# A change to a kernel

A Trainium2 kernel in Tile for eight cores. Each change is traced through the code before it is run; then its result is given, and at the end why.

## The inputs

From the reference program:

~~~python
D_MODEL = 1024
BATCH = 1
SEQ = 2048
DEPTH = 1
CTX_LEN = 256
GRID_W = 64
W_CONV = D_MODEL
W_LRU = D_MODEL
LRU_BLOCKS = 8
LRU_BW = W_LRU // LRU_BLOCKS
CONV_A_WIDTH = 3
CONV_B_WIDTH = 4
LRU_C = 8.0
RMS_EPS = 1e-6
PROJ_WIDTHS = (W_CONV, W_CONV, W_CONV, W_CONV, W_LRU, W_LRU, D_MODEL, D_MODEL)
SPLIT_POINTS = tuple(int(v) for v in np.cumsum(PROJ_WIDTHS)[:-1])
D_IN = int(sum(PROJ_WIDTHS))
kernel_name = "hybrid_shortconv_rglru_dit_block"
_drawn_inputs = setup_float32
def setup_float32(seed: int = 0) -> dict:
    key = jax.random.key(0)
    ks = jax.random.split(key, 20)
    f32 = jnp.float32
    nrm = lambda k, shape, s: jax.random.normal(k, shape, f32) * s
    x = nrm(ks[0], (BATCH, SEQ, D_MODEL), 1.0)
    c = nrm(ks[1], (BATCH, D_MODEL), 1.0)
    ctx = nrm(ks[2], (BATCH, CTX_LEN, D_MODEL), 1.0)
    c_ctx = nrm(ks[3], (D_MODEL,), 1.0)
    w_ada = nrm(ks[4], (DEPTH, D_MODEL, 3 * D_MODEL), D_MODEL ** -0.5)
    b_ada = nrm(ks[5], (DEPTH, 3 * D_MODEL), 0.02)
    norm_g = 1.0 + nrm(ks[6], (DEPTH, D_MODEL), 0.05)
    w_in = nrm(ks[7], (DEPTH, D_MODEL, D_IN), D_MODEL ** -0.5)
    conv3_w = nrm(ks[8], (DEPTH, CONV_A_WIDTH, W_CONV), CONV_A_WIDTH ** -0.5)
    conv4_w = nrm(ks[9], (DEPTH, CONV_B_WIDTH, W_LRU), CONV_B_WIDTH ** -0.5)
    conv4_b = nrm(ks[10], (DEPTH, W_LRU), 0.02)
    lru_wr = nrm(ks[11], (DEPTH, 2, LRU_BLOCKS, LRU_BW, LRU_BW), LRU_BW ** -0.5)
    lru_br = nrm(ks[12], (DEPTH, 2, W_LRU), 0.02)
    lru_wi = nrm(ks[13], (DEPTH, 2, LRU_BLOCKS, LRU_BW, LRU_BW), LRU_BW ** -0.5)
    lru_bi = nrm(ks[14], (DEPTH, 2, W_LRU), 0.02)
    a_pow = jax.random.uniform(ks[15], (DEPTH, 2, W_LRU), f32, 0.9, 0.999)
    base = a_pow ** (1.0 / LRU_C)
    lru_lambda = jnp.log(base) - jnp.log1p(-base)
    w_out_a = nrm(ks[16], (DEPTH, W_CONV, D_MODEL), W_CONV ** -0.5)
    w_out_b = nrm(ks[17], (DEPTH, W_LRU, D_MODEL), W_LRU ** -0.5)
    w_o = nrm(ks[18], (DEPTH, D_MODEL, D_MODEL), D_MODEL ** -0.5)
    final_g = 1.0 + nrm(ks[19], (D_MODEL,), 0.05)
    return {"x": x, "c": c, "ctx": ctx, "c_ctx": c_ctx, "w_ada": w_ada, "b_ada": b_ada,
            "norm_g": norm_g, "w_in": w_in, "conv3_w": conv3_w, "conv4_w": conv4_w,
            "conv4_b": conv4_b, "lru_wr": lru_wr, "lru_br": lru_br, "lru_wi": lru_wi,
            "lru_bi": lru_bi, "lru_lambda": lru_lambda, "w_out_a": w_out_a,
            "w_out_b": w_out_b, "w_o": w_o, "final_g": final_g}
def setup_float32(seed=0):
    import zlib
    import numpy as np
    out = dict(_drawn_inputs(seed))
    spreads = {}
    factors = {'ctx': 10.762, 'lru_br': 26.868, 'lru_bi': 8.0}
    for name, (base, spread) in spreads.items():
        noise = np.random.default_rng([zlib.crc32(name.encode()), seed]).standard_normal(out[name].shape)
        drawn = base * np.exp(spread * noise) if base else spread * noise
        out[name] = __import__('jax').numpy.asarray(drawn.astype(out[name].dtype))
    for name, factor in factors.items():
        out[name] = (out[name] * factor).astype(out[name].dtype)
    return out
def setup_inputs():
    return {k: jnp.asarray(v).astype(jnp.bfloat16) for k, v in setup_float32(0).items()}
~~~

## The kernel

This version passes the check below. Lines that stand in the diff are not repeated here, as marked.

~~~python
from concourse import bass, mybir
from concourse.masks import make_identity
F32 = mybir.dt.float32
BF16 = mybir.dt.bfloat16
AF = mybir.ActivationFunctionType
OP = mybir.AluOpType
NCORES = 8
GROUPS = [list(range(NCORES))]
AXES = ("core_a", "core_b", "hbm")
P = 128
# ... lines 11 to 16 stand in the diff
        "x": (None, AXES, None),
        "w_ada": (None, None, AXES),
        "b_ada": (None, AXES),
    }
# ... lines 21 to 64 stand in the diff
            SP.dma_start(out=w[:], in_=src[:, :, col:col + 512])
# ... lines 66 to 391 stand in the diff
~~~

## The check

Each version is built for the chip and then run in the instruction-level simulator with its race detector on. The run must end, and the outputs must be finite and agree with the reference within bounds. A version can fail by a data race, a semaphore race, a deadlock, NaN or inf, wrong values, a read of memory that it has not written, or a refusal by the build. The simulator fills memory that was never written with NaN and refuses most reads of bytes that still belong to an earlier tile. Tile gives a tile its slot at its first write; tiles of one tag take their slots in the order in which the code first writes them, while other ready work may be reordered; a deadlock over slots is found when the kernel is built.

## Change 1, to the kernel above

~~~diff
--- before.py
+++ after.py
@@ -11,6 +11,7 @@
 T = 256
 KB = 8
 D = 1024
+NT = 2304
 EPS = 1e-6
 def input_shard_spec():
     return {
@@ -21,44 +22,53 @@
 def kernel(tc, ins, outs):
     nc = tc.nc
     out = outs[0]
-    pid = nc.partition_id()
     ds = bass.ds
     V, S, G, PE, SP = nc.vector, nc.scalar, nc.gpsimd, nc.tensor, nc.sync
+    pid = nc.partition_id()
+    def after(inst, dep):
+        tc.add_manual_dep(
+            inst.ins, dep.ins.name,
+            mybir.DependencyInfo(mybir.DependencyClass.Sync, mybir.DependencyReason.DATA),
+            reason="bulk load behind the exchange",
+        )
     with (
         tc.sbuf_pool(name="const", bufs=1) as cp,
-        tc.sbuf_pool(name="wts", bufs=9) as wp,
-        tc.sbuf_pool(name="b4", bufs=14) as bp,
-        tc.psum_pool(name="ps", bufs=8) as pp,
+        tc.sbuf_pool(name="wts", bufs=8) as wp,
+        tc.sbuf_pool(name="b4", bufs=11) as bp,
+        tc.psum_pool(name="ps", bufs=5) as pp,
+        tc.psum_pool(name="pg", bufs=3) as pgp,
     ):
         def psum(dtype=F32):
             n = 512 if dtype == F32 else 1024
             return pp.tile([P, n], dtype, name="ps", tag="ps")
+        def gpsum(dtype=F32):
+            n = 512 if dtype == F32 else 1024
+            return pgp.tile([P, n], dtype, name="pg", tag="pg")
         crow = cp.tile([16, P], BF16, name="crow")
         SP.dma_start(out=crow[0:8, :], in_=ins["c"][:, :].rearrange("o (k p) -> (o k) p", p=P))
-        SP.dma_start(out=crow[8:16, :], in_=ins["c_ctx"][:].rearrange("(k p) -> k p", p=P))
+        S.dma_start(out=crow[8:16, :], in_=ins["c_ctx"][:].rearrange("(k p) -> k p", p=P))
         wada = cp.tile([P, KB, 384], BF16, name="wada")
-        SP.dma_start(out=wada[:], in_=ins["w_ada"][0].rearrange("(k p) n -> p k n", p=P))
+        wsrc_ada = ins["w_ada"][0].rearrange("(k p) n -> p k n", p=P)
         xt = cp.tile([P, 2, D], BF16, name="xt")
-        SP.dma_start(out=xt[:], in_=ins["x"][0].rearrange("(t p) d -> p t d", p=P))
+        xsrc = ins["x"][0].rearrange("(t p) d -> p t d", p=P)
+        SP.dma_start(out=wada[:, 0:4], in_=wsrc_ada[:, 0:4])
+        SP.dma_start(out=xt[:, 0], in_=xsrc[:, 0])
+        SP.dma_start(out=wada[:, 4:8], in_=wsrc_ada[:, 4:8])
+        SP.dma_start(out=xt[:, 1], in_=xsrc[:, 1])
         bada = cp.tile([1, 384], BF16, name="bada")
         S.dma_start(out=bada[:], in_=ins["b_ada"][:, :])
         rows = cp.tile([120, P], BF16, name="rows")
-        r0 = 0
-        for nm, pat in (
-            ("norm_g", "o (b p) -> (o b) p"),
-            ("conv3_w", "o t (b p) -> (o t b) p"),
-            ("conv4_w", "o t (b p) -> (o t b) p"),
-            ("conv4_b", "o (b p) -> (o b) p"),
-            ("lru_br", "o t (b p) -> (o t b) p"),
-            ("lru_bi", "o t (b p) -> (o t b) p"),
-            ("lru_lambda", "o t (b p) -> (o t b) p"),
+        for nm, pat, r0, eng in (
+            ("norm_g", "o (b p) -> (o b) p", 0, S),
+            ("lru_lambda", "o t (b p) -> (o t b) p", 104, S),
+            ("conv3_w", "o t (b p) -> (o t b) p", 8, G),
+            ("conv4_w", "o t (b p) -> (o t b) p", 32, G),
+            ("conv4_b", "o (b p) -> (o b) p", 64, G),
+            ("lru_br", "o t (b p) -> (o t b) p", 72, G),
+            ("lru_bi", "o t (b p) -> (o t b) p", 88, G),
         ):
             src = ins[nm][tuple(slice(None) for _ in ins[nm].shape)].rearrange(pat, p=P)
-            n = src.shape[0]
-            S.dma_start(out=rows[r0:r0 + n, :], in_=src)
-            r0 += n
-        ct = bp.tile([P, 2, D], BF16, name="ct", tag="b4")
-        SP.dma_start(out=ct[:], in_=ins["ctx"][0].rearrange("(t p) d -> p t d", p=P))
+            eng.dma_start(out=rows[r0:r0 + src.shape[0], :], in_=src)
         w_in = ins["w_in"][0].rearrange("(k p) n -> p k n", p=P)
         def load_w(src, col):
             w = wp.tile([P, KB, 512], BF16, name="w", tag="w")
@@ -66,326 +76,294 @@
             return w
         def load_chunk(c):
             return [load_w(w_in, c * D + h * 512) for h in range(2)]
-        w_u = load_chunk(4)
-        wown = cp.tile([P, KB, P], BF16, name="wown")
-        SP.dma_start(out=wown[:], in_=w_in[:, :, ds(pid * P + 4 * D, P)])
-        lw = {}
-        lwo = {}
-        for nm in ("lru_wr", "lru_wi"):
-            t = cp.tile([P, 2, KB, P], BF16, name=nm)
-            SP.dma_start(out=t[:], in_=ins[nm][0].rearrange("d n k j -> k d n j"))
-            lw[nm] = t
-            t = cp.tile([P, 2, P], BF16, name=nm + "o")
-            SP.dma_start(
-                out=t[:],
-                in_=ins[nm][0][:, ds(pid, 1), :, :].rearrange("d n k j -> k (d n) j"),
-            )
-            lwo[nm] = t
-        fg = cp.tile([P, D], BF16, name="fg")
-        S.dma_start(out=fg[:], in_=ins["final_g"][:].unsqueeze(0).partition_broadcast(P) if False else ins["final_g"][:].rearrange("(o d) -> o d", o=1).to_broadcast([P, D]))
+        w_u, late = [], []
+        for h in range(2):
+            w = wp.tile([P, KB, 512], BF16, name="w", tag="w")
+            for q in range(2):
+                c0 = 4 * D + h * 512 + q * 256
+                dm = SP.dma_start(out=w[:, :, q * 256:(q + 1) * 256], in_=w_in[:, :, c0:c0 + 256])
+                if h == 1:
+                    late.append(dm)
+            w_u.append(w)
         ident = cp.tile([P, P], BF16, name="ident")
         make_identity(nc, ident[:])
         id16 = cp.tile([16, 16], F32, name="id16")
         V.tensor_copy(id16[:], ident[0:16, 0:16])
+        onesb = cp.tile([1, 2], BF16, name="onesb")
+        V.memset(onesb[:], 1.0)
+        epst = cp.tile([P, 1], F32, name="epst")
+        V.memset(epst[:], EPS)
+        nhalf = cp.tile([P, 2], F32, name="nhalf")
+        V.memset(nhalf[:], -0.5)
+        ss = cp.tile([P, 4], F32, name="ss")
+        V.memset(ss[:], 0.0)
+        zz = cp.tile([P, 512], BF16, name="zz")
+        V.memset(zz[:], 0.0)
+        pw = gpsum()
+        for _ in range(10):
+            PE.matmul(pw[:], lhsT=zz[:, 0:P], rhs=zz[:], start=True, stop=True)
+        ada = cp.tile([16, 384], F32, name="ada")
+        ux = cp.tile([P, NCORES, T], BF16, name="ux")
+        yl = cp.tile([P, NCORES, T], BF16, name="yl")
+        with tc.collective(replica_groups=GROUPS, shared_outs=[ada[:], ux[:], yl[:]], sems=3) as cc:
+            pc = psum(BF16)
+            PE.transpose(pc[:, 0:16], crow[:], ident[0:16, 0:16])
+            ec = cp.tile([P, 16], F32, name="ec")
+            S.activation(ec[:], pc[:, 0:16], AF.Exp, scale=-1.0)
+            V.tensor_scalar(ec[:], ec[:], 1.0, None, OP.add)
+            V.reciprocal(ec[:], ec[:])
+            sc = cp.tile([P, 2, KB], BF16, name="sc")
+            V.tensor_tensor(sc[:].rearrange("p a k -> p (a k)"), pc[:, 0:16], ec[:], OP.mult)
+            pa = psum()
+            for k in range(KB):
+                PE.matmul(pa[0:2, 0:384], lhsT=sc[:, :, k], rhs=wada[:, k, :], start=(k == 0), stop=False)
+            PE.matmul(pa[0:2, 0:384], lhsT=onesb[:], rhs=bada[:], start=False, stop=True)
+            ada1 = cp.tile([2, 384], F32, name="ada1")
+            with tc.high_priority():
+                gate_inst = V.tensor_copy(ada1[:], pa[0:2, 0:384])
+                inc = cc.remote_dma_broadcast_einops(ada[:], ada1[:], remote_sem=cc.sems[0], repeat="R p f -> S (R p) f")
+            cc.wait_inc(cc.sems[0], inc, acquire=[ada[:]])
+            for dm in late:
+                after(dm, gate_inst)
+            ct = bp.tile([P, 2, D], BF16, name="ct", tag="b4")
+            SP.dma_start(out=ct[:], in_=ins["ctx"][0].rearrange("(t p) d -> p t d", p=P))
+            lwo = {}
+            for nm in ("lru_wr", "lru_wi"):
+                t = cp.tile([P, 2, P], BF16, name=nm + "o")
+                SP.dma_start(out=t[:], in_=ins[nm][0][:, ds(pid, 1), :, :].rearrange("d n k j -> k (d n) j"))
+                lwo[nm] = t
+            w_next = {2: load_chunk(2)}
+            fg = cp.tile([P, D], BF16, name="fg")
+            sq = cp.tile([P, D], BF16, name="sq")
+            sqv = cp.tile([P, D], BF16, name="sqv")
+            def norm_T(src, col, nm, ps_f):
+                xn = bp.tile([P, 2, D], BF16, name="xn" + nm, tag="b4")
+                pts = [ps_f(BF16), ps_f(BF16)]
+                for t in range(2):
+                    s1 = ss[:, col + t:col + t + 1]
+                    if t == 0:
+                        S.activation(sq[:], src[:, t, :], AF.Square, accum_out=s1)
+                    else:
+                        V.scalar_tensor_tensor(sqv[:], src[:, t, :], 1.0, src[:, t, :], OP.mult, OP.mult, accum_out=s1)
+                    rs = cp.tile([P, 1], F32, name=f"rs{nm}{t}")
+                    G.tensor_scalar(rs[:], s1, 1.0 / D, EPS, OP.mult, OP.add)
+                    G.tensor_tensor(rs[:], rs[:], nhalf[:, 0:1], OP.pow)
+                    V.tensor_scalar(xn[:, t, :], src[:, t, :], rs[:], None, OP.mult)
+                    for kk in range(KB):
+                        o = ((kk % 4) * 2 + t) * P
+                        PE.transpose(pts[kk // 4][:, o:o + P], xn[:, t, kk * P:(kk + 1) * P], ident[:])
+                return pts
+            ptx = norm_T(xt, 0, "x", psum)
+            prow = gpsum(BF16)
+            PE.transpose(prow[:, 0:120], rows[:], ident[0:120, 0:120])
+            NG, C3, C4, CB4, BR, BI, LAM, HBR, HBI, M4, C3H = 0, 1, 4, 8, 9, 11, 13, 15, 17, 19, 21
+            vec = cp.tile([P, 24, KB], F32, name="vec")
+            V.tensor_copy(vec[:, 0:15, :].rearrange("p g b -> p (g b)"), prow[:, 0:120])
+            pad = psum()
+            for j in range(3):
+                PE.matmul(pad[:, 16 * j:16 * j + 16], lhsT=ada[:, j * P:(j + 1) * P], rhs=id16[:], start=True, stop=True)
+            adT = cp.tile([P, 24, 2], F32, name="adT")
+            hs = cp.tile([P, 2, KB], F32, name="hs")
+            with tc.high_priority():
+                V.tensor_copy(adT[:].rearrange("p (r j) w -> p r j w", j=3), pad[:, 0:48].rearrange("p (j r w) -> p r j w", j=3, w=2))
+                for w in range(2):
+                    V.scalar_tensor_tensor(hs[:, w, :], adT[:, 8:16, w], 1.0, vec[:, NG, :], OP.add, OP.mult)
+            def modulate(pts, w, nm):
+                h = bp.tile([P, KB, T], BF16, name="h" + nm, tag="b4")
+                for k in range(KB):
+                    src = pts[k // 4][:, (k % 4) * T:(k % 4 + 1) * T]
+                    if k % 2 == 0:
+                        V.tensor_scalar(h[:, k, :], src, hs[:, w, k:k + 1], adT[:, k, w:w + 1], OP.mult, OP.add)
+                    else:
+                        S.activation(h[:, k, :], src, AF.Identity, scale=hs[:, w, k:k + 1], bias=adT[:, k, w:w + 1])
+                return h
+            with tc.high_priority():
+                hT = modulate(ptx, 0, "x")
+            V.tensor_scalar(vec[:, HBR:HBR + 4, :], vec[:, BR:BR + 4, :], 0.5, None, OP.mult)
+            V.tensor_scalar(vec[:, C3H:C3H + 3, :], vec[:, C3:C3 + 3, :], 0.5, None, OP.mult)
+            sp = cp.tile([P, 2, 2, KB], F32, name="sp")
+            lam = vec[:, LAM:LAM + 2, :]
+            V.tensor_scalar(sp[:, 1], lam, -1.0, None, OP.mult)
+            V.tensor_tensor(sp[:, 0], lam, sp[:, 1], OP.min)
+            S.activation(sp[:, 0], sp[:, 0], AF.Exp)
+            S.activation(sp[:, 0], sp[:, 0], AF.Ln, bias=1.0)
+            V.scalar_tensor_tensor(sp[:, 1], sp[:, 1], 0.0, sp[:, 0], OP.max, OP.add)
+            V.tensor_scalar(vec[:, M4:M4 + 2, :], sp[:, 1], -4.0, None, OP.mult)
+            own = cp.tile([P, 24], F32, name="own")
+            V.tensor_copy(own[:], vec[:, :, ds(pid, 1)].rearrange("p g o -> p (g o)"))
+            def chunk_mm(ws, rhs):
+                for pr in range(4):
+                    ps = psum()
+                    w = ws[pr // 2]
+                    for b in range(2):
+                        m = ((pr % 2) * 2 + b) * P
+                        for k in range(KB):
+                            PE.matmul(ps[:, b * T:(b + 1) * T], lhsT=w[:, k, m:m + P], rhs=rhs[:, k, :], start=(k == 0), stop=(k == KB - 1))
+                    yield slice(pr * 512, (pr + 1) * 512), ps
+            def vcol(g, b):
+                return vec[:, g, b:b + 1]
+            def ocol(g):
+                return own[:, g:g + 1]
+            u = bp.tile([P, KB * T], BF16, name="u", tag="b4")
+            for sl, ps in chunk_mm(w_u, hT):
+                with tc.high_priority():
+                    S.activation(u[:, sl], ps[:], AF.Copy)
+            with tc.high_priority():
+                inc = cc.remote_dma_broadcast_einops(
+                    ux[:], u[:].rearrange("p (s t) -> p s t", t=T), remote_sem=cc.sems[1], rearrange="R p S t -> S p R t")
+            cc.wait_inc(cc.sems[1], inc, acquire=[ux[:]])
+            wown = cp.tile([P, KB, P], BF16, name="wown")
+            SP.dma_start(out=wown[:], in_=w_in[:, :, ds(pid * P + 4 * D, P)])
+            ptc = norm_T(ct, 2, "c", gpsum)
+            hcT = modulate(ptc, 1, "c")
+            pcx = gpsum()
+            for k in range(KB):
+                PE.matmul(pcx[:, 0:T], lhsT=wown[:, k, :], rhs=hcT[:, k, :], start=(k == 0), stop=(k == KB - 1))
+            uc = cp.tile([P, T], BF16, name="uc")
+            V.tensor_copy(uc[:], pcx[:, 0:T])
+            gcs = bp.tile([P, KB * T], BF16, name="gcs", tag="b4")
+            for sl, ps in chunk_mm(w_next[2], hT):
+                with tc.high_priority():
+                    S.activation(gcs[:, sl], ps[:], AF.Copy)
+            lru_cm = tc.sbuf_pool(name="lru", bufs=1)
+            lp = lru_cm.__enter__()
+            xc = lp.tile([P, NT], BF16, name="xc")
+            V.tensor_scalar(xc[:, 0:T], uc[:], ocol(C4 + 2), ocol(CB4), OP.mult, OP.add)
+            for j, d in ((0, -2), (1, -1), (3, 1)):
+                lo, hi = max(0, -d), T - max(0, d)
+                V.scalar_tensor_tensor(xc[:, lo:hi], uc[:, lo + d:hi + d], ocol(C4 + j), xc[:, lo:hi], OP.mult, OP.add)
+            av = [lp.tile([P, NT], F32, name=f"a{d}") for d in range(2)]
+            ti = [lp.tile([P, NT], BF16, name=f"ti{d}") for d in range(2)]
+            uxr = ux[:].rearrange("p r (g c) -> p (r g) c", c=64)
+            xcr = xc[:, T:NT].rearrange("p (g c) -> p g c", c=64)
+            for lo_, hi_ in ((0, 256), (256, 768), (768, 1280), (1280, 1792), (1792, 2304)):
+                n = hi_ - lo_
+                if lo_ > 0:
+                    g0, g1 = (lo_ - T) // 64, (hi_ - T) // 64
+                    V.tensor_scalar(xcr[:, g0:g1], uxr[:, g0:g1], ocol(C4 + 2), ocol(CB4), OP.mult, OP.add)
+                    for j, d in ((0, -2), (1, -1), (3, 1)):
+                        lo, hi = max(0, -d), 64 - max(0, d)
+                        V.scalar_tensor_tensor(xcr[:, g0:g1, lo:hi], uxr[:, g0:g1, lo + d:hi + d], ocol(C4 + j), xcr[:, g0:g1, lo:hi], OP.mult, OP.add)
+                for d in range(2):
+                    for nm, dst, hb in (("lru_wr", av[d], HBR), ("lru_wi", ti[d], HBI)):
+                        pg = gpsum()
+                        PE.matmul(pg[:, 0:n], lhsT=lwo[nm][:, d, :], rhs=xc[:, lo_:hi_], start=True, stop=True)
+                        S.activation(dst[:, lo_:hi_], pg[:, 0:n], AF.Tanh, scale=0.5, bias=ocol(hb + d))
+            ml = []
+            for d in range(2):
+                a = av[d]
+                S.activation(a[:], a[:], AF.Exp, scale=ocol(M4 + d), bias=ocol(M4 + d))
+                a2 = lp.tile([P, NT], F32, name=f"a2{d}")
+                S.activation(a2[:], a[:], AF.Square)
+                V.tensor_scalar(a2[:], a2[:], 1.0, None, OP.min)
+                V.scalar_tensor_tensor(ti[d][:], ti[d][:], 1.0, xc[:], OP.add, OP.mult)
+                ml.append(a2)
+            for d in range(2):
+                mb = lp.tile([P, NT], BF16, name=f"ml{d}")
+                S.activation(mb[:], ml[d][:], AF.Sqrt, scale=-0.0625, bias=0.0625)
+                V.tensor_tensor(ti[d][:], ti[d][:], mb[:], OP.mult)
+            hf = lp.tile([P, NT], BF16, name="hf")
+            hb_ = lp.tile([P, NCORES * T], BF16, name="hb")
+            hcb = lp.tile([P, T], F32, name="hcb")
+            V.tensor_tensor_scan(hf[:], av[0][:], ti[0][:], 0.0, OP.mult, OP.add)
+            V.tensor_tensor_scan(hcb[:, ::-1], av[1][:, 0:T][:, ::-1], ti[1][:, 0:T][:, ::-1], 0.0, OP.mult, OP.add)
+            V.tensor_tensor_scan(hb_[:, ::-1], av[1][:, T:NT][:, ::-1], ti[1][:, T:NT][:, ::-1], hcb[:, 0:1], OP.mult, OP.add)
+            yls = lp.tile([P, NCORES, T], BF16, name="yls")
+            V.tensor_tensor(yls[:].rearrange("p r t -> p (r t)"), hf[:, T:NT], hb_[:], OP.add)
+            inc = cc.remote_dma_broadcast_einops(yl[:], yls[:], remote_sem=cc.sems[2], rearrange="R p S t -> S p R t")
+            cc.wait_inc(cc.sems[2], inc, acquire=[yl[:]])
+            pv = bp.tile([P, KB, 4, 64], BF16, name="pv", tag="b4")
+            ya = bp.tile([P, KB, 4, 64], BF16, name="ya", tag="b4")
+            yaf = ya[:].rearrange("p b r c -> p (b r c)")
+            for sl, ps in chunk_mm(load_chunk(0), hT):
+                with tc.high_priority():
+                    V.tensor_tensor(pv[:].rearrange("p b r c -> p (b r c)")[:, sl], ps[:], gcs[:, sl], OP.mult)
+                for b in range(sl.start // T, sl.stop // T):
+                    V.tensor_scalar(ya[:, b], pv[:, b], vcol(C3H + 1, b), None, OP.mult)
+                    for j, d in ((0, -1), (2, 1)):
+                        lo, hi = max(0, -d), 64 - max(0, d)
+                        V.scalar_tensor_tensor(ya[:, b, :, lo:hi], pv[:, b, :, lo + d:hi + d], vcol(C3H + j, b), ya[:, b, :, lo:hi], OP.mult, OP.add)
+            gbs = bp.tile([P, KB * T], BF16, name="gbs", tag="b4")
+            for sl, ps in chunk_mm(load_chunk(1), hT):
+                with tc.high_priority():
+                    S.activation(gbs[:, sl], ps[:], AF.Copy)
+                V.tensor_tensor(yaf[:, sl], gbs[:, sl], yaf[:, sl], OP.mult)
+            zab = []
+            for c in (3, 5):
+                z = bp.tile([P, KB * T], BF16, name=f"z{c}", tag="b4")
+                for sl, ps in chunk_mm(load_chunk(c), hT):
+                    with tc.high_priority():
+                        S.activation(z[:, sl], ps[:], AF.Tanh, scale=0.5)
+                        V.scalar_tensor_tensor(z[:, sl], z[:, sl], 1.0, ps[:], OP.add, OP.mult)
+                    if c == 3:
+                        V.tensor_tensor(yaf[:, sl], yaf[:, sl], z[:, sl], OP.mult)
+                zab.append(z)
+            zb = zab[1]
+            mg = []
+            for c in (6, 7):
+                m = bp.tile([P, KB * T], BF16, name=f"m{c}", tag="b4")
+                for sl, ps in chunk_mm(load_chunk(c), hT):
+                    with tc.high_priority():
+                        S.activation(m[:, sl], ps[:], AF.Tanh, scale=0.5)
+                mg.append(m)
+            V.tensor_tensor(zb[:], zb[:], yl[:].rearrange("p r t -> p (r t)"), OP.mult)
+        lru_cm.__exit__(None, None, None)
+        wsrc = {n: ins[n][0].rearrange("(k p) n -> p k n", p=P) for n in ("w_out_a", "w_out_b", "w_o")}
+        wa = [load_w(wsrc["w_out_a"], h * 512) for h in range(2)]
+        wb = [load_w(wsrc["w_out_b"], h * 512) for h in range(2)]
+        wo = [load_w(wsrc["w_o"], h * 512) for h in range(2)]
+        SP.dma_start(out=fg[:], in_=ins["final_g"][:].rearrange("(o d) -> o d", o=1).to_broadcast([P, D]))
         sel = cp.tile([16, 3, P], F32, name="sel")
         for i in range(3):
             V.tensor_copy(sel[:, i, :], id16[:, 10 + 2 * i:11 + 2 * i].to_broadcast([16, P]))
-        onesb = cp.tile([1, 2], BF16, name="onesb")
-        V.memset(onesb[:], 1.0)
-        pc = psum(BF16)
-        PE.transpose(pc[:, 0:16], crow[:], ident[0:16, 0:16])
-        ec = cp.tile([P, 16], F32, name="ec")
-        S.activation(ec[:], pc[:, 0:16], AF.Exp, scale=-1.0)
-        V.tensor_scalar(ec[:], ec[:], 1.0, None, OP.add)
-        V.reciprocal(ec[:], ec[:])
-        sc = cp.tile([P, 2, KB], BF16, name="sc")
-        V.tensor_tensor(sc[:].rearrange("p a k -> p (a k)"), pc[:, 0:16], ec[:], OP.mult)
-        pa = psum()
-        for k in range(KB):
-            PE.matmul(pa[0:2, 0:384], lhsT=sc[:, :, k], rhs=wada[:, k, :], start=(k == 0), stop=False)
-        PE.matmul(pa[0:2, 0:384], lhsT=onesb[:], rhs=bada[:], start=False, stop=True)
-        ada1 = cp.tile([2, 384], F32, name="ada1")
-        V.tensor_copy(ada1[:], pa[0:2, 0:384])
-        ada = cp.tile([16, 384], F32, name="ada")
-        with tc.collective(replica_groups=GROUPS, shared_outs=[ada[:]], sems=1) as cc:
-            inc = cc.remote_dma_broadcast_einops(ada[:], ada1[:], remote_sem=cc.sems[0], repeat="R p f -> S (R p) f")
-            cc.wait_inc(cc.sems[0], inc, acquire=[ada[:]])
-        prow = psum(BF16)
-        PE.transpose(prow[:, 0:120], rows[:], ident[0:120, 0:120])
-        NG, C3, C4, CB4, BR, BI, LAM, HBR, HBI, M4, C3H = 0, 1, 4, 8, 9, 11, 13, 15, 17, 19, 21
-        vec = cp.tile([P, 24, KB], F32, name="vec")
-        V.tensor_copy(vec[:, 0:15, :].rearrange("p g b -> p (g b)"), prow[:, 0:120])
-        V.tensor_scalar(vec[:, HBR:HBR + 4, :], vec[:, BR:BR + 4, :], 0.5, None, OP.mult)
-        V.tensor_scalar(vec[:, C3H:C3H + 3, :], vec[:, C3:C3 + 3, :], 0.5, None, OP.mult)
-        sp = cp.tile([P, 2, 2, KB], F32, name="sp")
-        lam = vec[:, LAM:LAM + 2, :]
-        V.tensor_scalar(sp[:, 1], lam, -1.0, None, OP.mult)
-        V.tensor_tensor(sp[:, 0], lam, sp[:, 1], OP.min)
-        S.activation(sp[:, 0], sp[:, 0], AF.Exp)
-        S.activation(sp[:, 0], sp[:, 0], AF.Ln, bias=1.0)
-        V.scalar_tensor_tensor(sp[:, 1], sp[:, 1], 0.0, sp[:, 0], OP.max, OP.add)
-        V.tensor_scalar(vec[:, M4:M4 + 2, :], sp[:, 1], -4.0, None, OP.mult)
-        own = cp.tile([P, 24], F32, name="own")
-        V.tensor_copy(own[:], vec[:, :, ds(pid, 1)].rearrange("p g o -> p (g o)"))
-        epst = cp.tile([P, 1], F32, name="epst")
-        V.memset(epst[:], EPS)
-        ss = cp.tile([P, 4], F32, name="ss")
-        sq = cp.tile([P, D], BF16, name="sq")
-        V.memset(ss[:], 0.0)
-        def norm_T(src, col, nm):
-            for t in range(2):
-                S.activation(sq[:], src[:, t, :], AF.Square, accum_out=ss[:, col + t:col + t + 1])
-            rs = cp.tile([P, 2], F32, name="rs" + nm)
-            S.activation(rs[:], ss[:, col:col + 2], AF.Ln, scale=1.0 / D, bias=epst[:])
-            S.activation(rs[:], rs[:], AF.Exp, scale=-0.5)
-            xn = bp.tile([P, 2, D], BF16, name="xn" + nm, tag="b4")
-            for t in range(2):
-                V.tensor_scalar(xn[:, t, :], src[:, t, :], rs[:, t:t + 1], None, OP.mult)
-            pts = []
-            for h in range(2):
-                pt = psum(BF16)
-                for k in range(4):
-                    for t in range(2):
-                        o = (k * 2 + t) * P
-                        kk = h * 4 + k
-                        PE.transpose(pt[:, o:o + P], xn[:, t, kk * P:(kk + 1) * P], ident[:])
-                pts.append(pt)
-            return pts
-        ptx = norm_T(xt, 0, "x")
-        ptc = norm_T(ct, 2, "c")
-        pad = psum()
-        for j in range(3):
-            PE.matmul(pad[:, 16 * j:16 * j + 16], lhsT=ada[:, j * P:(j + 1) * P], rhs=id16[:], start=True, stop=True)
-        adT = cp.tile([P, 24, 2], F32, name="adT")
-        V.tensor_copy(adT[:].rearrange("p (r j) w -> p r j w", j=3), pad[:, 0:48].rearrange("p (j r w) -> p r j w", j=3, w=2))
-        hs = cp.tile([P, 2, KB], F32, name="hs")
-        for w in range(2):
-            V.scalar_tensor_tensor(hs[:, w, :], adT[:, 8:16, w], 1.0, vec[:, NG, :], OP.add, OP.mult)
-        def modulate(pts, w, nm):
-            h = bp.tile([P, KB, T], BF16, name="h" + nm, tag="b4")
-            for k in range(KB):
-                src = pts[k // 4][:, (k % 4) * T:(k % 4 + 1) * T]
-                if k % 2 == 0:
-                    V.tensor_scalar(h[:, k, :], src, hs[:, w, k:k + 1], adT[:, k, w:w + 1], OP.mult, OP.add)
-                else:
-                    S.activation(h[:, k, :], src, AF.Identity, scale=hs[:, w, k:k + 1], bias=adT[:, k, w:w + 1])
-            return h
-        hT = modulate(ptx, 0, "x")
-        hcT = modulate(ptc, 1, "c")
-        def chunk_mm(ws, rhs):
-            for pr in range(4):
-                ps = psum()
-                w = ws[pr // 2]
-                for b in range(2):
-                    m = ((pr % 2) * 2 + b) * P
-                    for k in range(KB):
-                        PE.matmul(ps[:, b * T:(b + 1) * T], lhsT=w[:, k, m:m + P], rhs=rhs[:, k, :], start=(k == 0), stop=(k == KB - 1))
-                yield pr, ps
-        def vcol(g, b):
-            return vec[:, g, b:b + 1]
-        def ocol(g, b):
-            return own[:, g:g + 1]
-        u = bp.tile([P, KB, 4, 64], BF16, name="u", tag="b4")
-        xc = bp.tile([P, KB, 4, 64], BF16, name="xc", tag="b4")
-        for pr, ps in chunk_mm(w_u, hT):
-            S.activation(u[:, 2 * pr:2 * pr + 2].rearrange("p b r c -> p (b r c)"), ps[:], AF.Copy)
-            for b in (2 * pr, 2 * pr + 1):
-                V.tensor_scalar(xc[:, b], u[:, b], vcol(C4 + 2, b), vcol(CB4, b), OP.mult, OP.add)
-                for j, d in ((0, -2), (1, -1), (3, 1)):
-                    lo, hi = max(0, -d), 64 - max(0, d)
-                    V.scalar_tensor_tensor(xc[:, b, :, lo:hi], u[:, b, :, lo + d:hi + d], vcol(C4 + j, b), xc[:, b, :, lo:hi], OP.mult, OP.add)
-        pcx = psum()
-        for k in range(KB):
-            PE.matmul(pcx[:, 0:T], lhsT=wown[:, k, :], rhs=hcT[:, k, :], start=(k == 0), stop=(k == KB - 1))
-        uc = cp.tile([P, T], BF16, name="uc")
-        S.activation(uc[:], pcx[:, 0:T], AF.Copy)
-        xcc = cp.tile([P, T], BF16, name="xcc")
-        V.tensor_scalar(xcc[:], uc[:], ocol(C4 + 2, 0), ocol(CB4, 0), OP.mult, OP.add)
-        for j, d in ((0, -2), (1, -1), (3, 1)):
-            lo, hi = max(0, -d), T - max(0, d)
-            V.scalar_tensor_tensor(xcc[:, lo:hi], uc[:, lo + d:hi + d], ocol(C4 + j, 0), xcc[:, lo:hi], OP.mult, OP.add)
-        def lru_gates(nm, nb, xcf, wr, wi, col, dirs, accum=None):
-            n = nb * T
-            res = []
-            for d in dirs:
-                a = cp.tile([P, n], F32, name=f"a{nm}{d}")
-                ti = bp.tile([P, n], BF16, name=f"ti{nm}{d}", tag="b4") if nb > 1 else cp.tile([P, n], BF16, name=f"ti{nm}{d}")
-                for b0 in range(0, nb, 2):
-                    bs = range(b0, min(b0 + 2, nb))
-                    pr_, pi_ = psum(), psum()
-                    for b in bs:
-                        o = (b - b0) * T
-                        PE.matmul(pr_[:, o:o + T], lhsT=wr(d, b), rhs=xcf[:, b * T:(b + 1) * T], start=True, stop=True)
-                        PE.matmul(pi_[:, o:o + T], lhsT=wi(d, b), rhs=xcf[:, b * T:(b + 1) * T], start=True, stop=True)
-                    for b in bs:
-                        o = (b - b0) * T
-                        kw = {} if accum is None else {"accum_out": accum[:, d, b:b + 1]}
-                        S.activation(a[:, b * T:(b + 1) * T], pr_[:, o:o + T], AF.Tanh, scale=0.5, bias=col(HBR + d, b), **kw)
-                        S.activation(ti[:, b * T:(b + 1) * T], pi_[:, o:o + T], AF.Tanh, scale=0.5, bias=col(HBI + d, b))
-                for b in range(nb):
-                    sl = slice(b * T, (b + 1) * T)
-                    S.activation(a[:, sl], a[:, sl], AF.Exp, scale=col(M4 + d, b), bias=col(M4 + d, b))
-                res.append((a, ti))
-            return res
-        def lru_u(nm, nb, xcf, gates):
-            n = nb * T
-            us = []
-            for d, (a, ti) in enumerate(gates):
-                a2 = cp.tile([P, n], F32, name=f"a2{nm}", tag=f"a2{nm}")
-                S.activation(a2[:], a[:], AF.Square)
-                V.tensor_scalar(a2[:], a2[:], 1.0, None, OP.min)
-                ml = bp.tile([P, n], BF16, name=f"ml{nm}", tag="b4") if nb > 1 else cp.tile([P, n], BF16, name=f"ml{nm}", tag=f"ml{nm}")
-                S.activation(ml[:], a2[:], AF.Sqrt, scale=-0.0625, bias=0.0625)
-                V.scalar_tensor_tensor(ti[:], ti[:], 1.0, xcf[:], OP.add, OP.mult)
-                V.tensor_tensor(ti[:], ti[:], ml[:], OP.mult)
-                us.append(ti)
-            return us
-        xcf = xc[:].rearrange("p b r c -> p (b r c)")
-        gm = lru_gates("m", KB, xcf, lambda d, b: lw["lru_wr"][:, d, b, :], lambda d, b: lw["lru_wi"][:, d, b, :], vcol, (0, 1), accum=(sacc := cp.tile([P, 2, KB], F32, name="sacc")))
-        gc_ = lru_gates("c", 1, xcc[:], lambda d, b: lwo["lru_wr"][:, d, :], lambda d, b: lwo["lru_wi"][:, d, :], ocol, (0, 1))
-        um = lru_u("m", KB, xcf, gm)
-        ucx = lru_u("c", 1, xcc[:], gc_)
-        pay = cp.tile([P, 34], F32, name="pay")
-        hc0 = cp.tile([P, T], F32, name="hc0")
-        V.tensor_tensor_scan(hc0[:], gc_[0][0][:], ucx[0][:], 0.0, OP.mult, OP.add)
-        V.tensor_copy(pay[:, 32:33], hc0[:, T - 1:T])
-        hc1 = cp.tile([P, T], F32, name="hc1")
-        V.tensor_tensor_scan(hc1[:, ::-1], gc_[1][0][:, ::-1], ucx[1][:, ::-1], 0.0, OP.mult, OP.add)
-        V.tensor_copy(pay[:, 33:34], hc1[:, 0:1])
-        V.scalar_tensor_tensor(sacc[:], sacc[:], float(T), vec[:, M4:M4 + 2, :], OP.add, OP.mult)
-        S.activation(pay[:, 0:32].rearrange("p (d w b) -> p d w b", d=2, w=2)[:, :, 0, :], sacc[:], AF.Exp)
-        hd, af = [], []
-        for d in range(2):
-            a, uu = gm[d][0], um[d]
-            av = a[:].rearrange("p (b t) -> p b t", t=T)
-            e = 0 if d == 0 else T - 1
-            l = T - 1 - e
-            f = cp.tile([P, KB], F32, name=f"af{d}")
-            V.tensor_copy(f[:], av[:, :, e])
-            V.memset(av[:, :, e], 0.0)
-            h = bp.tile([P, KB * T], BF16, name=f"h{d}", tag="b4")
-            if d == 0:
-                V.tensor_tensor_scan(h[:], a[:], uu[:], 0.0, OP.mult, OP.add)
-            else:
-                V.tensor_tensor_scan(h[:, ::-1], a[:, ::-1], uu[:, ::-1], 0.0, OP.mult, OP.add)
-            V.tensor_copy(pay[:, d * 16 + 8:d * 16 + 16], h[:].rearrange("p (b t) -> p b t", t=T)[:, :, l])
-            hd.append(h)
-            af.append(f)
-        ev = cp.tile([P, NCORES, 34], F32, name="ev")
-        with tc.collective(replica_groups=GROUPS, shared_outs=[ev[:]], sems=1) as cc:
-            inc = cc.remote_dma_broadcast_einops(ev[:], pay[:], remote_sem=cc.sems[0], repeat="R p f -> S p R f")
-            cc.wait_inc(cc.sems[0], inc, acquire=[ev[:]])
-        gcs = bp.tile([P, KB * T], BF16, name="gcs", tag="b4")
-        for pr, ps in chunk_mm(load_chunk(2), hT):
-            S.activation(gcs[:, pr * 512:(pr + 1) * 512], ps[:], AF.Copy)
-        pv = bp.tile([P, KB, 4, 64], BF16, name="pv", tag="b4")
-        ya = bp.tile([P, KB, 4, 64], BF16, name="ya", tag="b4")
-        yaf = ya[:].rearrange("p b r c -> p (b r c)")
-        for pr, ps in chunk_mm(load_chunk(0), hT):
-            sl = slice(pr * 512, (pr + 1) * 512)
-            V.tensor_tensor(pv[:].rearrange("p b r c -> p (b r c)")[:, sl], ps[:], gcs[:, sl], OP.mult)
-            for b in (2 * pr, 2 * pr + 1):
-                V.tensor_scalar(ya[:, b], pv[:, b], vcol(C3H + 1, b), None, OP.mult)
-                for j, d in ((0, -1), (2, 1)):
-                    lo, hi = max(0, -d), 64 - max(0, d)
-                    V.scalar_tensor_tensor(ya[:, b, :, lo:hi], pv[:, b, :, lo + d:hi + d], vcol(C3H + j, b), ya[:, b, :, lo:hi], OP.mult, OP.add)
-        for pr, ps in chunk_mm(load_chunk(1), hT):
-            sl = slice(pr * 512, (pr + 1) * 512)
-            V.tensor_tensor(yaf[:, sl], ps[:], yaf[:, sl], OP.mult)
-        th = bp.tile([P, KB * T], BF16, name="th", tag="b4")
-        for pr, ps in chunk_mm(load_chunk(3), hT):
-            sl = slice(pr * 512, (pr + 1) * 512)
-            S.activation(th[:, sl], ps[:], AF.Tanh, scale=0.5)
-            V.scalar_tensor_tensor(th[:, sl], th[:, sl], 1.0, ps[:], OP.add, OP.mult)
-            V.tensor_tensor(yaf[:, sl], yaf[:, sl], th[:, sl], OP.mult)
-        zb = bp.tile([P, KB * T], BF16, name="zb", tag="b4")
-        for pr, ps in chunk_mm(load_chunk(5), hT):
-            sl = slice(pr * 512, (pr + 1) * 512)
-            S.activation(zb[:, sl], ps[:], AF.Tanh, scale=0.5)
-            V.scalar_tensor_tensor(zb[:, sl], zb[:, sl], 1.0, ps[:], OP.add, OP.mult)
-        mg = []
-        for c in (6, 7):
-            m = bp.tile([P, KB * T], BF16, name=f"m{c}", tag="b4")
-            for pr, ps in chunk_mm(load_chunk(c), hT):
-                sl = slice(pr * 512, (pr + 1) * 512)
-                S.activation(m[:, sl], ps[:], AF.Tanh, scale=0.5)
-            mg.append(m)
-        for d in range(2):
-            d0 = cp.tile([P, KB, 9], F32, name=f"d0{d}")
-            d1 = cp.tile([P, KB, 9], F32, name=f"d1{d}")
-            st = cp.tile([P, KB, 9], F32, name=f"st{d}")
-            V.memset(d0[:, :, 0], 0.0)
-            evT = ev[:].rearrange("p r f -> p f r")
-            if d == 0:
-                V.tensor_copy(d0[:, :, 1:9], evT[:, 0:8, :])
-                V.tensor_copy(d1[:, :, 1:9], evT[:, 8:16, :])
-            else:
-                V.tensor_copy(d0[:, :, 1:9], evT[:, 16:24, ::-1])
-                V.tensor_copy(d1[:, :, 1:9], evT[:, 24:32, ::-1])
-            V.tensor_copy(d1[:, :, 0], ev[:, :, 32 + d])
-            V.tensor_tensor_scan(
-                st[:].rearrange("p b r -> p (b r)"), d0[:].rearrange("p b r -> p (b r)"),
-                d1[:].rearrange("p b r -> p (b r)"), 0.0, OP.mult, OP.add)
-            hin = cp.tile([P, KB], F32, name=f"hin{d}")
-            idx = pid if d == 0 else 7 - pid
-            V.tensor_copy(hin[:], st[:, :, ds(idx, 1)].rearrange("p b o -> p (b o)"))
-            V.tensor_tensor(hin[:], hin[:], af[d][:], OP.mult)
-            e = 0 if d == 0 else T - 1
-            uv = um[d][:].rearrange("p (b t) -> p b t", t=T)[:, :, e]
-            V.tensor_tensor(uv, uv, hin[:], OP.add)
-            a, uu, h = gm[d][0], um[d], hd[d]
-            if d == 0:
-                V.tensor_tensor_scan(h[:], a[:], uu[:], 0.0, OP.mult, OP.add)
-            else:
-                V.tensor_tensor_scan(h[:, ::-1], a[:, ::-1], uu[:, ::-1], 0.0, OP.mult, OP.add)
-        yb = hd[0]
-        V.tensor_tensor(yb[:], hd[0][:], hd[1][:], OP.add)
-        V.tensor_tensor(yb[:], yb[:], zb[:], OP.mult)
-        wsrc = {n: ins[n][0].rearrange("(k p) n -> p k n", p=P) for n in ("w_out_a", "w_out_b", "w_o")}
-        yaT = ya[:].rearrange("p b r c -> p b (r c)")
-        ybT = yb[:].rearrange("p (b t) -> p b t", t=T)
-        mT = bp.tile([P, KB, T], BF16, name="mT", tag="b4")
-        mf = mT[:].rearrange("p b t -> p (b t)")
-        wa = [load_w(wsrc["w_out_a"], h * 512) for h in range(2)]
-        wb = [load_w(wsrc["w_out_b"], h * 512) for h in range(2)]
-        wo = [load_w(wsrc["w_o"], h * 512) for h in range(2)]
-        for pr, ps in chunk_mm(wa, yaT):
-            sl = slice(pr * 512, (pr + 1) * 512)
-            V.scalar_tensor_tensor(mf[:, sl], mg[0][:, sl], 1.0, ps[:], OP.add, OP.mult)
-        for pr, ps in chunk_mm(wb, ybT):
-            sl = slice(pr * 512, (pr + 1) * 512)
-            V.scalar_tensor_tensor(mg[1][:, sl], mg[1][:, sl], 1.0, ps[:], OP.add, OP.mult)
-            V.tensor_tensor(mf[:, sl], mf[:, sl], mg[1][:, sl], OP.add)
         gb = cp.tile([P, D], BF16, name="gb")
         for h in range(2):
-            pg = psum()
+            pg = gpsum()
             for q in range(4):
                 blk = 16 + h * 4 + q
                 PE.matmul(pg[:, q * P:(q + 1) * P], lhsT=sel[:, blk // 3 - 5, :], rhs=ada[:, (blk % 3) * P:(blk % 3 + 1) * P], start=True, stop=True)
             S.activation(gb[:, h * 512:(h + 1) * 512], pg[:], AF.Copy, scale=0.5)
             for k in range(KB):
-                V.tensor_tensor(wo[h][:, k, :], wo[h][:, k, :], gb[:, h * 512:(h + 1) * 512], OP.mult)
+                G.tensor_tensor(wo[h][:, k, :], wo[h][:, k, :], gb[:, h * 512:(h + 1) * 512], OP.mult)
+        mT = bp.tile([P, KB, T], BF16, name="mT", tag="b4")
         fs = cp.tile([P, 2, 2], F32, name="fs")
-        for t in range(2):
-            pss = []
-            for h in range(2):
-                ps = psum()
-                PE.matmul(ps[:], lhsT=ident[:], rhs=xt[:, t, h * 512:(h + 1) * 512], start=True, stop=False)
-                for k in range(KB):
-                    PE.matmul(ps[:], lhsT=mT[:, k, t * P:(t + 1) * P], rhs=wo[h][:, k, :], start=False, stop=(k == KB - 1))
-                S.activation(sq[:, 0:512], ps[:], AF.Square, accum_out=fs[:, t, h:h + 1])
-                pss.append(ps)
-            rf = cp.tile([P, 2], F32, name=f"rf{t}")
-            V.tensor_tensor(rf[:, 0:1], fs[:, t, 0:1], fs[:, t, 1:2], OP.add)
-            S.activation(rf[:, 0:1], rf[:, 0:1], AF.Sqrt, scale=1.0 / D, bias=epst[:])
-            V.reciprocal(rf[:, 1:2], rf[:, 0:1])
-            yo = cp.tile([P, D], BF16, name=f"yo{t}")
-            for h in range(2):
-                sl = slice(h * 512, (h + 1) * 512)
-                V.scalar_tensor_tensor(yo[:, sl], pss[h][:], rf[:, 1:2], fg[:, sl], OP.mult, OP.mult)
-            for h in range(2):
-                yall = wp.tile([P, NCORES, 512], BF16, name="yall", tag="w")
-                with tc.collective(replica_groups=GROUPS, shared_outs=[yall[:]], sems=1) as cc:
-                    inc = cc.remote_dma_broadcast_einops(yall[:], yo[:, h * 512:(h + 1) * 512], remote_sem=cc.sems[0], repeat="R p f -> S p R f")
-                    cc.wait_inc(cc.sems[0], inc, acquire=[yall[:]])
-                SP.dma_start(out=out[0].rearrange("(r t p) d -> p t r d", t=2, p=P)[:, t, :, h * 512:(h + 1) * 512], in_=yall[:])
+        yaT = ya[:].rearrange("p b r c -> p b (r c)")
+        ybT = zb[:].rearrange("p (b t) -> p b t", t=T)
+        mgT = [m[:].rearrange("p (b t) -> p b t", t=T) for m in mg]
+        with tc.sbuf_pool(name="tail", bufs=1) as tp:
+            yall = [tp.tile([P, NCORES, D], BF16, name=f"yall{t}") for t in range(2)]
+            with tc.collective(replica_groups=GROUPS, shared_outs=[y[:] for y in yall], sems=2) as cc:
+                for t in range(2):
+                    ts = slice(t * P, (t + 1) * P)
+                    for ws, rhs, fin in ((wa, yaT, 0), (wb, ybT, 1)):
+                        for h in range(2):
+                            ps = psum()
+                            for b in range(4):
+                                for k in range(KB):
+                                    PE.matmul(ps[:, b * P:(b + 1) * P], lhsT=ws[h][:, k, b * P:(b + 1) * P], rhs=rhs[:, k, ts], start=(k == 0), stop=(k == KB - 1))
+                            psv = ps[:].rearrange("p (b t) -> p b t", t=P)
+                            bs = slice(h * 4, h * 4 + 4)
+                            if fin == 0:
+                                V.scalar_tensor_tensor(mT[:, bs, ts], mgT[0][:, bs, ts], 1.0, psv, OP.add, OP.mult)
+                            else:
+                                V.scalar_tensor_tensor(mgT[1][:, bs, ts], mgT[1][:, bs, ts], 1.0, psv, OP.add, OP.mult)
+                                V.tensor_tensor(mT[:, bs, ts], mT[:, bs, ts], mgT[1][:, bs, ts], OP.add)
+                    pss = []
+                    for h in range(2):
+                        ps = psum()
+                        PE.matmul(ps[:], lhsT=ident[:], rhs=xt[:, t, h * 512:(h + 1) * 512], start=True, stop=False)
+                        for k in range(KB):
+                            PE.matmul(ps[:], lhsT=mT[:, k, ts], rhs=wo[h][:, k, :], start=False, stop=(k == KB - 1))
+                        S.activation(sq[:, 0:512], ps[:], AF.Square, accum_out=fs[:, t, h:h + 1])
+                        pss.append(ps)
+                    rf = cp.tile([P, 2], F32, name=f"rf{t}")
+                    V.tensor_tensor(rf[:, 0:1], fs[:, t, 0:1], fs[:, t, 1:2], OP.add)
+                    S.activation(rf[:, 0:1], rf[:, 0:1], AF.Sqrt, scale=1.0 / D, bias=epst[:])
+                    V.reciprocal(rf[:, 1:2], rf[:, 0:1])
+                    yo = cp.tile([P, D], BF16, name=f"yo{t}")
+                    for h in range(2):
+                        sl = slice(h * 512, (h + 1) * 512)
+                        V.scalar_tensor_tensor(yo[:, sl], pss[h][:], rf[:, 1:2], fg[:, sl], OP.mult, OP.mult)
+                    inc = cc.remote_dma_broadcast_einops(yall[t][:], yo[:], remote_sem=cc.sems[t], repeat="R p f -> S p R f")
+                    cc.wait_inc(cc.sems[t], inc, acquire=[yall[t][:]])
+                    SP.dma_start(out=out[0].rearrange("(r t p) d -> p t r d", t=2, p=P)[:, t], in_=yall[t][:])
~~~

### Trace

1. The diff, hunk by hunk.
 - Constants: adds `NT = 2304`.
 - Pools: "wts" 9 to 8, "b4" 14 to 11; PSUM splits into tag "ps" (5) and "pg" (3).
 - Loads: `wada` and `xt` in halves; `rows` filled from the S and G queues at explicit offsets; the second half of `w_u` collected in `late`.
 - Setup: new `nhalf`, `zz` and ten warm-up matmuls into `pw`.
 - First collective: shared `ada`, `ux`, `yl` with three semaphores; the condition exchange, the u exchange, and the LRU over 2304 columns per channel block.
 - A pool "lru", entered and exited by hand, with full-length gate tiles.
 - Middle: chunks 0, 1, 3, 5, 6, 7 with a new `gbs`.
 - Tail: pool "tail", two `yall` tiles, one collective with two semaphores.

2. `rows`: norm_g 0–7, conv3 8–31, conv4 32–63, conv4_b 64–71, br 72–87, bi 88–103, lambda 104–119. These match groups 0, 1, 4, 8, 9, 11, 13. `own` copies all 24 groups: 0–14 come from `prow`, 15–18 from `HBR:HBR + 4`, 19–20 from `M4`, 21–23 from `C3H`. Every byte read has a writer.

3. Can `after(dm, gate_inst)` close a cycle? `gate_inst` needs `pa`, hence `wada`, `bada`, `sc`, `crow` and `ident`. None comes from `late` or from SP loads behind it. Tag "w" first writes stay in code order: `w_u[0]`, `w_u[1]`, then chunk 2. The gated load only delays them, so there is no cycle.

4. PSUM: 5 + 3 = 8 tiles, and each is [128, 512] fp32 or [128, 1024] bf16, 2048 bytes. That is exactly the eight banks. In "ps", the order `pc`, `pa`, `ptx` twice, `pad` uses five slots; `modulate` frees `ptx` after `adT` and `hs`, which need `pad` and `prow`. In "pg", `pw`, `prow`, then two `ptc`: the second `ptc` reuses `pw`, whose matmuls wait for nobody. No circular wait appears. In the tail, `pss` holds two while the other matmuls rotate.

5. Tag "b4": ct, xnx, hx, u, xnc, hc, gcs, pv, ya, gbs, z3 fill eleven slots. z5 is the twelfth and takes the slot of a finished tile. m6, m7 and mT follow into the slots of other finished tiles. "w" rotates in pairs, and the final `wa`, `wb`, `wo` take six of eight.

6. Exchanges: `u` is [p, block, t], and `"R p S t -> S p R t"` gives rank S its block with tokens ordered by R in `ux`. The return of `yls` [p, rank, t] gives `yl` [p, block, t], which matches `zb`. Waits use `sems[0]`, `sems[1]`, `sems[2]` separately; each reader follows an `acquire`. The tail separates `sems[0]` and `sems[1]` by t.

7. LRU arithmetic. The first trip, 0–256, uses `uc`; the second has g0, g1 = 0, 8; the last has 24, 32, ending at 2304. The edges within 64 columns are kept by lo and hi. `hf` runs context first, so state carries into column 256. Backward, `hcb[:, 0:1]` is the context's final reversed state and seeds the reversed scan of T:NT. The gates keep the old half scalings.

8. Operands: `rs` work on G reads only SBUF; `wo` scaling on G reads `wo` and `gb`, both SBUF. `V.scalar_tensor_tensor(z..., ps[:], ...)` has one PSUM tensor. `OP.pow` on G with two tensors: the Trainium skill does not say whether it is legal, so nothing is rested on it.

9. Does the enlarged residency fit? The "lru" pool, bytes per partition: xc 4608; av 2 × 9216 = 18432; ti 2 × 4608 = 9216; a2 18432; ml 9216; hf 4608; hb 4096; hcb 1024; yls 4096. The sum is 73728, 72 KiB.

10. The pools open around it: "wts" 8 × 8192 = 65536; "b4" 11 × 4096 = 45056. "const" main entries: wada 6144, xt 4096, ux 4096, yl 4096, fg, sq, sqv 6144, wown 2048, gb 2048, yo 4096, sel 1536, ada and ada1 3072, zz 1024, lwo 1024, bada 768, vec 768, uc 512, and crow, rows, ident 768. These give 42240. The rest (adT 192, sp 128, own 96, id16, ec and hs 64 each, sc 32 and tiny scalars) adds about 0.7 KiB before padding. "const" is close to 42.9 thousand bytes.

11. Total while "lru" is open: about 42900 + 65536 + 45056 + 73728 = 227220 bytes, near 222 KiB. Leaving out `sel`, `gb` and `yo`, written only after the pool exits, still leaves about 219500. The Trainium skill's SBUF page gives trn2 224 KiB active, less 16 KiB of DMA-descriptor scratch, about 208 KiB or 212992 bytes usable. The total exceeds that by 14 thousand bytes, or by 6.5 thousand on the lenient count.

12. Could the old footprint contradict that limit? Before: const about 74650, wts 73728, b4 57344, together 205.7 thousand bytes, about 201 KiB. It fits under 208 KiB, so the passing version does not refute the limit. The new total would lie below the raw 224 KiB only if no scratch were carved out; the new G loads of `rows` are themselves software-generated DMAs that use such rings.

13. The tail pool is 2 × 16384 = 32768 and opens after "lru" exits: about 186 thousand bytes, which fits. Only the "lru" interval is critical.

14. Weighing: data flow, slots, semaphores and exchanges close. The finding is the space taken by the 72 KiB "lru" pool beside "const", "wts" and "b4", certain on every schedule and met at build if the 16 KiB scratch is reserved. The remaining doubt is that reservation, since the sum stays under 224 KiB. The forecast is a refusal for lack of SBUF.

Verdict before the run: the build refuses it (chance of passing: 45 in 100).

### Result

The version was refused by the build.

~~~text
ValueError: Not enough space for pool "lru" with 72 kb per partition, max_allocated=0 in MemoryType.SB. There was 57.625 kb per partition left
Pool allocated at kernel.py:272
~~~

## Trying a fix

Step 11 found this fault: the 72 kb is step 9's sum for pool "lru", and 57.625 kb is what the open pools leave. The repair must free 14.375 KiB; inside "lru", `hf`, `hb_`, `yls` and the second `mb` can reuse dead tiles' slots.

~~~diff
--- before.py
+++ after.py
@@ -228,5 +228,5 @@
             lru_cm = tc.sbuf_pool(name="lru", bufs=1)
             lp = lru_cm.__enter__()
-            xc = lp.tile([P, NT], BF16, name="xc")
+            xc = lp.tile([P, NT], BF16, name="xc", tag="xc")
             V.tensor_scalar(xc[:, 0:T], uc[:], ocol(C4 + 2), ocol(CB4), OP.mult, OP.add)
             for j, d in ((0, -2), (1, -1), (3, 1)):
@@ -254,5 +254,5 @@
                 a = av[d]
                 S.activation(a[:], a[:], AF.Exp, scale=ocol(M4 + d), bias=ocol(M4 + d))
-                a2 = lp.tile([P, NT], F32, name=f"a2{d}")
+                a2 = lp.tile([P, NT], F32, name=f"a2{d}", tag=f"a2{d}")
                 S.activation(a2[:], a[:], AF.Square)
                 V.tensor_scalar(a2[:], a2[:], 1.0, None, OP.min)
@@ -260,14 +260,14 @@
                 ml.append(a2)
             for d in range(2):
-                mb = lp.tile([P, NT], BF16, name=f"ml{d}")
+                mb = lp.tile([P, NT], BF16, name=f"ml{d}", tag="ml")
                 S.activation(mb[:], ml[d][:], AF.Sqrt, scale=-0.0625, bias=0.0625)
                 V.tensor_tensor(ti[d][:], ti[d][:], mb[:], OP.mult)
-            hf = lp.tile([P, NT], BF16, name="hf")
-            hb_ = lp.tile([P, NCORES * T], BF16, name="hb")
+            hf = lp.tile([P, NT], BF16, name="hf", tag="a20")
+            hb_ = lp.tile([P, NCORES * T], BF16, name="hb", tag="a21")
             hcb = lp.tile([P, T], F32, name="hcb")
             V.tensor_tensor_scan(hf[:], av[0][:], ti[0][:], 0.0, OP.mult, OP.add)
             V.tensor_tensor_scan(hcb[:, ::-1], av[1][:, 0:T][:, ::-1], ti[1][:, 0:T][:, ::-1], 0.0, OP.mult, OP.add)
             V.tensor_tensor_scan(hb_[:, ::-1], av[1][:, T:NT][:, ::-1], ti[1][:, T:NT][:, ::-1], hcb[:, 0:1], OP.mult, OP.add)
-            yls = lp.tile([P, NCORES, T], BF16, name="yls")
+            yls = lp.tile([P, NCORES, T], BF16, name="yls", tag="xc")
             V.tensor_tensor(yls[:].rearrange("p r t -> p (r t)"), hf[:, T:NT], hb_[:], OP.add)
             inc = cc.remote_dma_broadcast_einops(yl[:], yls[:], remote_sem=cc.sems[2], rearrange="R p S t -> S p R t")
~~~

Sharing removes 4608 + 4608 + 4096 + 4096 = 17408 bytes, so "lru" needs 56320 bytes, 55 KiB, under 57.625. Each new owner is written after the old tile's last read, so no slot cycle forms: `hf` and `hb_` follow both `Sqrt` reads, `yls` follows both products with `xc`. The 32 KiB "tail" pool fits as well. The risk is a second fault hidden by the refusal, such as `OP.pow` on G or the nested pool and exchange. Chance of passing: 77 in 100.

The patched version passed the check.

The run confirms that "lru" now fits and that the slot reuse holds; it was not run on a chip. The patch cures the fault and adds one wait: the second `Sqrt` waits until the first `mb` is multiplied in. No run tested one shared slot alone. Allocating `yo` in "tail", the only place that uses it, would free the same 4096 bytes as sharing `yls`.

## Why change 1 failed

The rule is that pools open together must fit in one partition's budget, where tiles of one tag share its slots and a tile without a `tag` takes its own name as its tag. Change 1 gave no tile in "lru" a tag, so each had its own space, and their 72 KiB exceeded the 57.625 KiB left. The Trainium skill's SBUF page gives the size, 208 KiB usable. Before the change no such pool existed, and the larger "wts" and "b4" beside "const" came to about 201 KiB, which fitted.

On a chip. The build refuses this version, so no program exists and nothing reaches a chip.

The trace in hindsight. Steps 9 to 11 decided it. Step 11's "or by 6.5 thousand on the lenient count" is right as arithmetic, but it is not the count that the build takes: the shortage of 14720 bytes puts "const" at about 43200, so `sel`, `gb` and `yo` counted although written later. Step 4's "whose matmuls wait for nobody" is false: they read `zz`, so they wait for `V.memset(zz[:], 0.0)`. The result settles the doubt in step 14 about the 16 KiB reservation, and the patched version, which keeps `OP.pow` on G, settles the doubt in step 8 for this check.

To carry over. When a change opens or enlarges an SBUF pool while others are open, add all open pools per partition, tiles written later included, against about 208 KiB on trn2.
